# A change to a kernel

A Trainium2 kernel in raw Bass. Each change is traced through the code before it is run; then its result is given, and at the end why.

## The inputs

From the reference program:

~~~python
D_MODEL = 1024
BATCH = 1
SEQ = 512
DEPTH = 1
D_MIX = D_MODEL
D_ATTN = D_MIX // 2
D_LRU = D_MIX - D_ATTN
HEAD_DIM = 64
N_ATTN_HEADS = D_ATTN // HEAD_DIM
N_LRU_BLOCKS = 8
LRU_BLOCK = D_LRU // N_LRU_BLOCKS
CONV_WIDTH = 4
LRU_C = 8.0
Q_BLOCK = 128
N_GROUPS = 4
EXPERTS_PER_GROUP = 4
N_EXPERTS = N_GROUPS * EXPERTS_PER_GROUP
TOP_K_IN_GROUP = 2
D_EXPERT = D_MODEL // 2
LN_EPS = 1e-5
RMS_EPS = 1e-6
NEG_INF = -1e30
DEEPNORM_ALPHA = (2.0 * DEPTH) ** 0.25
DEEPNORM_BETA = (8.0 * DEPTH) ** -0.25
D_IN = 3 * D_ATTN + N_ATTN_HEADS + 2 * D_LRU
_first_inputs = first_inputs
_narrow_inputs = first_inputs
GRID_W = 64
CTX_LEN = 256
NA_HEADS = 8
NA_WIN_R = 8
NA_WIN_C = 16
GQA_HEADS = 8
GQA_KV_HEADS = 2
ROPE_THETA = 10000.0
N_EXPERTS_2 = 32
TOP_K = 4
D_FF = D_MODEL
SWIGLU_LIMIT = 7.0
SWIGLU_ALPHA = 1.702
EXPERT_BLOCK = 128
NORM_EPS = 1e-6
NA_WIDTH = NA_HEADS * HEAD_DIM
GQA_WIDTH = GQA_HEADS * HEAD_DIM
GQA_KV_WIDTH = GQA_KV_HEADS * HEAD_DIM
def setup_inputs(seed=0):
    out = dict(first_inputs(seed))
    for name, value in second_inputs(seed + 1).items():
        if name != "x":
            out[name + "_2"] = value
    return out
def setup_inputs(seed=0):
    import zlib
    import numpy as np
    out = dict(_drawn_inputs(seed))
    spreads = {}
    factors = {'ctx_2': 6.953,
     'c_ctx_2': 2.818,
     'b_mod_2': 8.0,
     'g_pre_mix_2': 8.0,
     'g_post_mix_2': 8.0,
     'g_pre_ffn_2': 8.0,
     'g_post_ffn_2': 28.038,
     'rpb_2': 51.382,
     'g_qnorm_2': 8.0,
     'g_knorm_2': 8.0,
     'b_router_2': 47.466,
     'b_gu_2': 43.319,
     'b_dn_2': 64.0}
    for name, (base, spread) in spreads.items():
        noise = np.random.default_rng([zlib.crc32(name.encode()), seed]).standard_normal(out[name].shape)
        drawn = base * np.exp(spread * noise) if base else spread * noise
        out[name] = __import__('jax').numpy.asarray(drawn.astype(out[name].dtype))
    for name, factor in factors.items():
        out[name] = (out[name] * factor).astype(out[name].dtype)
    return out
~~~

## The kernel

This version passes the check below. Parts that the changes do not touch are left out, as marked.

~~~python
from collections import namedtuple
from contextlib import ExitStack, contextmanager
import concourse.bass as bass
from concourse import mybir
F32 = mybir.dt.float32
F32R = mybir.dt.float32r
I32 = mybir.dt.int32
U32 = mybir.dt.uint32
ALU = mybir.AluOpType
ACT = mybir.ActivationFunctionType
AX = mybir.AxisListType
P = 128
D = 1024
KD = D // P
T = 512
TT = T // P
CTX = 256
TC = CTX // P
HD = 64
NH = 8
DA = 512
# ... lines 22 to 24 left out
HI_SLOTS = 3
# ... lines 26 to 45 left out
    before = nc.snapshot_sems()
# ... lines 47 to 62 left out
    s.after, s.offset, s.ahead, s.ahead_landed = after, offset, 0, ()
    s.raw = pieces([k.ring[:, i, :] for i in range(slots)], split)
    s.lo = pieces([k.ring_lo[:, i, :] for i in range(slots)], split)
    s.hi = pieces([k.hi_ring[:, i, :] for i in range(HI_SLOTS)] + list(more_hi), split)
# ... lines 67 to 74 left out
    dst = s.raw[c % slots]
    if len(src.shape) == 3:
        dst = dst.rearrange("p (a b) -> p a b", a=src.shape[1])
# ... lines 78 to 113 left out
def chunk_halves(pe, k, s, c, width, per=0, j=0):
    pe.wait_ge(s.lo_made, per * j + c + 1)
    hi = s.hi[c % len(s.hi)].rearrange("p (a b) -> p a b", b=width)
    lo = s.lo[c % len(s.lo)].rearrange("p (a b) -> p a b", b=width)
    return hi, lo
NBIAS = 6 * KD
COLUMNS = {}
def column_rows(a):
    rows = [("conv_w", a["conv_w"].rearrange("o w (j p) -> (o w j) p", p=P)),
            ("conv_b", a["conv_b"].rearrange("o (j p) -> (o j) p", p=P)),
            ("b_rg", a["b_rg"].rearrange("o (j p) -> (o j) p", p=P)),
            ("b_ig", a["b_ig"].rearrange("o (j p) -> (o j) p", p=P)),
            ("lam", a["lru_lambda"].rearrange("o (j p) -> (o j) p", p=P)),
            ("g_lru", a["g_lru"].rearrange("o (j p) -> (o j) p", p=P)),
# ... lines 128 to 133 left out
    at = 0
# ... lines 135 to 139 left out
    at = COLUMNS[name][0] + j
# ... lines 141 to 144 left out
class Modulation:
# ... lines 146 to 158 left out
    def load(self, pool, c):
        slot, n = self.place[c], self.use(c)
        if n:
            pool.wait_ge(self.s.acc, [b for b in range(c) if self.place[b] == slot][-1] + 1)
        _, w, _, piece = self.jobs[c // KD][0:4]
# ... lines 164 to 179 left out
    def sum(self, k, pe, jobs):
        for i in jobs:
            pe.wait_ge(self.s.acc, KD * (i + 1))
            if i >= 2:
                pe.wait_ge(self.s.reduced, i - 1)
            for kd in range(KD):
                bank = k.psum[:, self.pairs[i % 2] + kd // 4, P * (kd % 4):P * (kd % 4) + P]
                ins = pe.transpose(bank, self.acc[i % NACC][:, kd * P:(kd + 1) * P], k.ident[:])
            ins.then_inc(self.s.summed, 1)
    def put(self, k, dve, jobs):
        for i in jobs:
# ... lines 191 to 193 left out
            pair = k.psum[:, self.pairs[i % 2]:self.pairs[i % 2] + 2, :].rearrange("p b (m n) -> p (b m) n", n=P)
# ... lines 195 to 210 left out
    def copy_rows(self, k, act):
        n = len(self.jobs)
        act.wait_ge(self.s.rows_turned, 1)
        act.activation(k.arena[0:n * KD, ROWS_AT:ROWS_AT + P], k.psum[0:n * KD, 6, 0:P], ACT.Copy).then_inc(self.s.rows_made, 1)
    def store_rows(self, k, sp):
        for i, job in enumerate(self.jobs):
            k.mod_stores += 1
            sp.dma_start(job[7].rearrange("o (k p) -> (o k) p", p=P),
                         k.arena[i * KD:(i + 1) * KD, ROWS_AT:ROWS_AT + P]).then_inc(k.mod_stored, 16)
ZEROS_AT = 24596
DECAY_AT = 3
def first_in(nc, k, a, xn, u, chunks, whole, ada, acc, later, held):
    rows, nrows = column_rows(a)
    outs = [(n, use, i) for n, ch in enumerate(chunks) for use in ch["uses"]
            for i in range(TT if use["kind"] == "T" else 2)]
    after = [sum(o[0] <= n for o in outs) for n in range(len(chunks))]
    at = k.small
# ... lines 228 to 234 left out
    turned, bias_turned = k.psum[:, 0, 0:nrows], k.psum[:, 1, 0:2 * NBIAS]
    direct = [k.psum[:, i, 0:KD] for i in range(2)]
    zeros = k.arena[0:1, ZEROS_AT:ZEROS_AT + RPB_PAD]
    PAIRS, TURN = (2, 4), (6, 7, 2, 3, 4, 5, 6, 7)
    with stage(nc) as ctx:
        s = sems(nc, ctx, "in1", "loaded", "made", "cols_turned", "copied", "sig", "done", "silu", "zero", "padded", "ready",
# ... lines 241 to 280 left out
        def _(pool):
            link = chain(pool, s.done)
            link(pool.memset(k.ident[:], 0.0))
            pool.affine_select(out=k.ident[:], in_=k.ident[:], compare_op=ALU.not_equal, fill=1.0, base=0,
                               pattern=[[-1, P]], channel_multiplier=1).then_inc(s.made, 1)
# ... lines 286 to 305 left out
            for c in range(len(mod.place)):
                if c == mod.early:
                    pool.wait_ge(s.turned, KD)
                mod.load(pool, c)
        @block.tensor
        def _(pe):
# ... lines 312 to 325 left out
            def turn_x(i):
                for t in range(TT):
                    ins = pe.transpose(k.psum[:, TURN[i], t * P:(t + 1) * P], xn[:, t, i * P:(i + 1) * P], k.ident[:])
                ins.then_inc(s.turned, 1)
            pe.wait_ge(s.loaded, 16 * (len(rows) + 2))
            pe.wait_ge(s.made, 1)
# ... lines 332 to 345 left out
            for kk in range(KD):
                if kk < 2:
                    pe.wait_ge(s.whole, kk + 1)
# ... lines 349 to 380 left out
        def _(act):
# ... lines 382 to 386 left out
            act.activation(k.silu[:], k.cols[:, COLUMNS["c1"][0]:COLUMNS["c1"][0] + 3 * KD], ACT.Sigmoid).then_inc(s.sig, 1)
# ... lines 388 to 393 left out
            for i in range(KD):
                act.wait_ge(s.turned, i + 1)
                if i >= 2:
                    act.wait_ge(s.u_lo, i - 1)
                act.activation(whole[i % 2], k.psum[:, TURN[i], :], ACT.Identity, bias=k.mod["sh1"][:, i:i + 1],
                               scale=k.mod["sc1"][:, i:i + 1]).then_inc(s.whole, 1)
                act.wait_ge(s.whole, i + 1)
                act.activation(u[0][:, i, :], whole[i % 2], ACT.Copy).then_inc(s.u_hi, 1)
# ... lines 402 to 415 left out
        def _(dve):
# ... lines 417 to 437 left out
            def put(i, name, extra):
                pair = k.psum[:, PAIRS[i]:PAIRS[i] + 2, :].rearrange("p b (m n) -> p (b m) n", n=P)
                dve.wait_ge(s.summed, i + 1)
                dve.tensor_reduce(total[i], pair, AX.X, ALU.add).then_inc(s.reduced, 1)
# ... lines 442 to 457 left out
            dve.tensor_copy(k.cols[:], turned).then_inc(s.copied, 1)
# ... lines 459 to 466 left out
            for t in range(TT):
                dve.tensor_scalar(xn[:, t, :], k.x[:, t, :], aggr[:, t, 0:1], rstd[:, t:t + 1],
                                  ALU.subtract, ALU.mult).then_inc(s.normed, 1)
# ... lines 470 to 479 left out
            for i in range(KD):
                dve.wait_ge(s.u_hi, i + 1)
                dve.tensor_tensor(u[1][:, i, :], whole[i % 2], u[0][:, i, :].bitcast(F32), ALU.subtract).then_inc(s.u_lo, 1)
# ... lines 483 to 494 left out
def normalise(nc, k, name, src, ntt, width, dst, centre, eps, gain=None, bias=None, store=None, gate=None):
    halves = width // 512
    with stage(nc) as ctx:
        s = sems(nc, ctx, name, "rows", "chain", "ready", "root", "done", "stored")
        at = k.small
# ... lines 500 to 584 left out
def gates_and_lru(nc, k, a, u, z, rest, small, cumulate, xb, gb, xc, r, ig, gl, out, fixed, mod_rows, mod):
# ... lines 586 to 588 left out
    with stage(nc) as ctx:
# ... lines 590 to 600 left out
        e, y, y2, log, turned = (small[:, 32 * i:32 * i + 32] for i in range(5))
# ... lines 602 to 606 left out
        def slot(n):
# ... lines 608 to 611 left out
        def _(pool):
# ... lines 613 to 627 left out
            pool.memset(fixed.parts[64:P].bitcast(F32), 0.0).then_inc(s.fixed, 1)
# ... lines 629 to 633 left out
        def _(sp):
# ... lines 635 to 642 left out
            def load_mod(n):
# ... lines 644 to 646 left out
                sp.dma_start(k.ring[:, slot(n), :], a["w_mod_2"][0, kd * P:(kd + 1) * P, c * CHUNK:(c + 1) * CHUNK]
                             ).then_inc(mod_landed[slot(n)], 16)
# ... lines 649 to 657 left out
        def _(dve):
            link = chain(dve, s.chain)
            def convolve(pair):
                for tap in (2, 1, 0):
                    for j in (2 * pair, 2 * pair + 1):
                        if tap == 2:
                            dve.wait_ge(s.taps, j + 1)
                        else:
                            dve.wait_ge(s.conv, 6 * pair + 2 * (2 - tap) + j % 2 - 1)
# ... lines 667 to 679 left out
            dve.wait_ge(s.turned, 1)
            link(dve.tensor_reduce(by_tile(turned), k.psum[:, 7, :].rearrange("p (t g m) -> p t m g", t=TT, g=GROUPS)[:, :, 0:NH, :],
                                   AX.X, ALU.add))
            dve.scalar_tensor_tensor(out=e, in0=turned, scalar=-1.0, in1=turned, op0=ALU.mult, op1=ALU.max).then_inc(s.absolute, 1)
# ... lines 684 to 688 left out
            for group in range(3):
                dve.tensor_tensor(padded[:, :, 32 * group:32 * group + NH], by_tile(turned), by_tile(log),
                                  ALU.subtract).then_inc(s.logged, 1)
# ... lines 692 to 705 left out
            dve.tensor_tensor(rest, summed, fixed.parts[0:NF].bitcast(F32), ALU.subtract).then_inc(s.part_rest, 1)
# ... lines 707 to 713 left out
        def _(pe):
            def modulate(n):
                c, kd = mod_chunks[n]
                if n >= 2:
                    pe.wait_ge(mod_landed[slot(n)], 16 * ((n - 2) // MOD_SLOTS + 1))
# ... lines 719 to 749 left out
            ins.then_inc(s.turned, 1)
# ... lines 751 to 761 left out
        def _(act):
# ... lines 763 to 795 left out
            act.activation(fixed.parts[0:NF], summed, ACT.Copy).then_inc(s.part_hi, 1)
# ... lines 797 to 800 left out
            act.activation(fixed.parts[32:32 + NH], rest[32:32 + NH], ACT.Copy).then_inc(s.part_hi, 1)
# ... lines 802 to 804 left out
            for b in range(CHUNK // 512):
                act.activation(mod_rows[32 * b:32 * b + 2, 0:512], k.psum[32 * b:32 * b + 2, 4, :], ACT.Copy)
            act.wait_ge(s.mod_used, len(mod_chunks))
            for b in (0, 1):
                act.activation(mod_rows[32 * b:32 * b + 2, 512:1024], k.psum[32 * b:32 * b + 2, 5, :], ACT.Copy)
def attend(nc, k, name, spec, probs, turned, make, first=(), ahead=()):
# ... lines 811 to 820 stand in the diff
        return (u - 4) // 2, (u - 4) % 2
    def leaving(u):
        return (u - 8) // TILES if u >= 8 and u % TILES == 0 and u < NU + 5 else None
    at, m = {}, len(first)
    for u in range(STEPS):
        if 2 <= u <= NU + 1:
            for i in range(len(parts(u - 2))):
                at["p", u - 2, i] = m
                m += 1
# ... lines 830 to 839 stand in the diff
                 "split", "mixed", "out_hi", "out_lo")
        hooks = make(nc, ctx)
        neg_max, total, inverse = k.small[:, 0:2], k.small[:, 8:12], k.small[:, 16:20]
        block = ctx.enter_context(nc.Block())
        load_ahead(nc, k, block, name, ahead)
# ... lines 845 to 848 left out
        def bank(m, n):
            return k.psum[:, 4 + m % 2, 0:n]
        @block.gpsimd
        def _(pool):
            hooks.pool(pool)
# ... lines 854 to 861 stand in the diff
            def score(u):
                h, t = u // TILES, u % TILES
                if t == 0:
                    hooks.queries_ready(pe, h)
                if u in needed:
                    pe.wait_ge(s.split, needed[u])
                if u == 0 and first:
                    pe.wait_ge(s.split, len(first))
                if u >= 2:
                    pe.wait_ge(s.exp_done, u - 1)
                for cols, lhs, rhs, start, stop in spec.products(h, t):
                    ins = pe.matmul(logits[:, u % 2, cols], lhs, rhs, start=start, stop=stop)
                ins.then_inc(s.scored, 1)
            def turn_probs(u):
                pe.wait_ge(s.scaled, u + 1)
                for i, (g0, g1) in enumerate(parts(u)):
                    fill(at["p", u, i], [probs[u % 3][:, g * P:(g + 1) * P] for g in range(g0, g1)])
            def mix(pair, half):
# ... lines 880 to 886 stand in the diff
                        pe.wait_ge(s.out_hi, h - 1)
                        if spec.splits:
                            pe.wait_ge(s.out_lo, h - 1)
                entries = spec.mix(h, pair % 2)
                middle = (len(entries) + 1) // 2
# ... lines 892 to 897 stand in the diff
                    ins = pe.matmul(dst, v_lo, p_hi, start=False, stop=n == len(entries) - 1)
                ins.then_inc(s.mixed, 1)
            for m, group in enumerate(first):
                fill(m, group["src"])
            for u in range(STEPS):
                if u < NU:
                    score(u)
                if 2 <= u <= NU + 1:
# ... lines 906 to 908 left out
                for i, group in enumerate(spec.late.get(u, ())):
                    fill(at["l", u, i], group["src"])
        @block.scalar
        def _(act):
            def rounded(m, dst, src):
                act.wait_ge(s.turned, m + 1)
                act.activation(dst, src, ACT.Copy).then_inc(s.rounded, 1)
            def exp(u):
                act.wait_ge(s.max_ready, u + 1)
                if u >= 3:
                    act.wait_ge(s.turned, at["p", u - 3, len(parts(u - 3)) - 1] + 1)
                if u >= 4:
                    act.wait_ge(s.inverted, u - 3)
                n = spec.n(u % TILES)
# ... lines 923 to 925 left out
            for m, group in enumerate(first):
                rounded(m, group["hi"], bank(m, group["hi"].shape[-1]))
            for u in range(STEPS):
                if 2 <= u <= NU + 1:
                    v = u - 2
                    if v >= 4 and v % 2 == 0:
# ... lines 932 to 938 stand in the diff
                for i, group in enumerate(spec.late.get(u, ())):
                    if group["after"]:
                        act.wait_ge(s.scored, group["after"])
                    rounded(at["l", u, i], group["hi"], bank(at["l", u, i], group["hi"].shape[-1]))
                hooks.act_step(act, u, s)
                if leaving(u) is not None:
                    h = leaving(u)
                    act.wait_ge(s.mixed, 4 * h + 4)
                    dst, rows = spec.out(h)[0], spec.out(h)[2]
                    act.activation(dst, k.psum[rows, 6 + h % 2, :], ACT.Copy).then_inc(s.out_hi, 1)
        @block.vector
        def _(dve):
            def rest(m, dst, src, half):
                dve.wait_ge(s.rounded, m + 1)
                dve.tensor_tensor(dst, src, half.bitcast(F32), ALU.subtract).then_inc(s.split, 1)
            def find_max(u):
                h, t = u // TILES, u % TILES
                dve.wait_ge(s.scored, u + 1)
                if spec.bias is not None:
                    part, bias = spec.bias(logits[:, u % 2, :], h, t)
# ... lines 959 to 962 left out
                dve.tensor_reduce(neg_max[:, u % 2:u % 2 + 1], logits[:, u % 2, 0:spec.n(t)], AX.X, ALU.max,
# ... lines 964 to 969 left out
            def scale(u):
                part = probs[u % 3][:, 0:spec.n(u % TILES)]
# ... lines 972 to 974 left out
            for m, group in enumerate(first):
                rows = group["rows"]
                rest(m, group["lo"], k.psum[rows, 4 + m % 2, 0:group["lo"].shape[-1]], group["hi"][rows])
            for u in range(STEPS):
                if u < NU:
                    find_max(u)
                if 1 <= u <= NU:
                    invert(u - 1)
                    scale(u - 1)
                if 2 <= u <= NU + 1:
# ... lines 985 to 990 stand in the diff
                    m, rows = at["l", u, i], group["rows"]
                    rest(m, group["lo"], k.psum[rows, 4 + m % 2, 0:group["lo"].shape[-1]], group["hi"][rows])
                hooks.dve_step(dve, u, s)
                if spec.splits and leaving(u - 1) is not None:
                    h = leaving(u - 1)
                    out_hi, out_lo, rows = spec.out(h)
                    dve.wait_ge(s.out_hi, h + 1)
                    dve.tensor_tensor(out_lo, k.psum[rows, 6 + h % 2, :], out_hi.bitcast(F32), ALU.subtract).then_inc(s.out_lo, 1)
def forgetting_attention(nc, k, a, q, kf, v, o, fixed, mod_rows, bias_rows, following, raw):
    keys = k.ring_lo[:, 0:2, :].rearrange("p a n -> p (a n)").rearrange("p (s j n) -> p s j n", s=2, j=4)
    k_hi, k_lo = keys[:, 0], keys[:, 1]
    values = k.ring_lo[:, 2:4, :].rearrange("p a n -> p (a n)").rearrange("p (s b n) -> p s b n", s=2, b=TT)
    v_hi, v_lo = values[:, 0], values[:, 1]
    padded = fixed.padded
    probs, turned = probabilities(k)
# ... lines 1006 to 1011 stand in the diff
        q_hi, q_lo = padded[:, h % 2, 0, t * P:n], padded[:, h % 2, 1, t * P:n]
        key_hi, key_lo = k_hi[:, h // 2, 0:n], k_lo[:, h // 2, 0:n]
        return [(cols, fixed.neg[:, h, :], fixed.parts[:, 0:n], True, False), (cols, q_hi, key_hi, False, False),
                (cols, q_lo, key_hi, False, False), (cols, q_hi, key_lo, False, False),
                (last, fixed.ident, fixed.causal, False, True)]
    def mix(h, pair):
        cols = slice(P * (h // 2), P * (h // 2) + P)
        return [(v_hi[:, b, cols], v_lo[:, b, cols], b, int(b > 2 * pair), 2) for b in range(2 * pair + 2)]
    def out(h):
        rows = slice(HD * (h % 2), HD * (h % 2) + HD)
        return o[rows, h // 2, :], None, rows
    spec.products, spec.mix, spec.out = products, mix, out
    def make(nc, ctx):
        s = sems(nc, ctx, "fap", "k_hi", "k_lo", "v_hi", "v_lo", "q_hi", "q_lo", "rows_loaded", "gain_loaded", "row",
                 "rows_made", "rows_stored", "w_landed")
        hooks = Parts()
        def halves(h, which):
            rows = slice(HD * (h % 2), HD * (h % 2) + HD)
            return padded[rows, h % 2, which, :], q[rows, h // 2, :]
# ... lines 1031 to 1074 left out
        def q_lo(dve, h):
            dve.wait_ge(s.q_hi, h + 1)
            dst, src = halves(h, 1)
            dve.tensor_tensor(dst, src, halves(h, 0)[0].bitcast(F32), ALU.subtract).then_inc(s.q_lo, 1)
        def key_hi(act, j):
            act.activation(k_hi[:, j, :], kf[:, j, :], ACT.Copy).then_inc(s.k_hi, 1)
        def key_lo(dve, j):
            dve.wait_ge(s.k_hi, j + 1)
            dve.tensor_tensor(k_lo[:, j, :], kf[:, j, :], k_hi[:, j, :].bitcast(F32), ALU.subtract).then_inc(s.k_lo, 1)
        def value_hi(act, i):
            act.activation(v_hi[:, 2 * i:2 * i + 2, :], v[:, 2 * i:2 * i + 2, :], ACT.Copy).then_inc(s.v_hi, 1)
        def value_lo(dve, i):
            dve.wait_ge(s.v_hi, i + 1)
            dve.tensor_tensor(v_lo[:, 2 * i:2 * i + 2, :], v[:, 2 * i:2 * i + 2, :],
                              v_hi[:, 2 * i:2 * i + 2, :].bitcast(F32), ALU.subtract).then_inc(s.v_lo, 1)
# ... lines 1090 to 1118 left out
        hooks.values_ready = lambda pe: pe.wait_ge(s.v_lo, 2)
        return hooks
    attend(nc, k, "fa", spec, probs, turned, make)
def block_one_mixer(nc, k, a):
# ... lines 1123 to 1131 left out
    arena = k.arena
# ... lines 1133 to 1136 left out
    def area(first, n, cols, dtype=F32):
# ... lines 1138 to 1144 left out
    def put_f(dst, j0, offset=0, scale=1.0):
# ... lines 1146 to 1167 left out
    fixed.parts, fixed.third = tail[:, 1024:1024 + T], k.hi_ring[:, 0, 1024:1024 + T]
# ... lines 1169 to 1177 left out
    halves = [k.hi_ring[:, i, :].rearrange("p (j n) -> p j n", n=T) for i in range(3)] + [area(12288, 4, T, F32R)]
# ... lines 1179 to 1181 left out
    branches.whole = [x[:, j, :] for x in (o, lru) for j in range(4)]
    branches.gain = [col(k, name, j) for name in ("g_attn", "g_lru") for j in range(4)]
    branches.parts = (lru, o)
# ... lines 1185 to 1189 left out
    rows = [k.rows[:, 0, :]] + [k.ring[:, 4 + i // 2, D * (i % 2):D * (i % 2) + D] for i in range(4)]
# ... lines 1191 to 1204 left out
def project_and_normalise(nc, k, name, first, mixed, weights, tmp, upper, lower, last, rows, routers, xn, u):
    W = sum(ws.shape[1] for ws, _ in routers)
    router, bias = router_weights(k, W), router_bias(k, W)
    at = k.small
# ... lines 1209 to 1212 left out
    hi, lo, raw = weights
    two = lambda t: x_rows(k.psum[:, 2 * (t % 2):2 * (t % 2) + 2, :])
    x_rows = lambda ap: ap.rearrange("p a n -> p (a n)")
    with stage(nc) as ctx:
        s = sems(nc, ctx, name, "rows", "router", "last", "w_hi", "w_lo", "multiplied", "emptied", "chain", "squared1", "inverted1",
# ... lines 1218 to 1221 left out
        def _(sp):
            if first:
                sp.dma_start(k.pair[0:4 * KD, 0, 0:P], first.columns[1]).then_inc(s.columns, 16)
            if last is not None:
                sp.dma_start(raw[3].rearrange("p (a b) -> p a b", a=last.shape[1]), last).then_inc(s.last, 16)
# ... lines 1227 to 1241 left out
        def _(pe):
# ... lines 1243 to 1286 left out
            def turn_tile(t):
# ... lines 1288 to 1293 left out
                ins.then_inc(s.turned, 1)
# ... lines 1295 to 1311 left out
        def _(act):
# ... lines 1313 to 1317 left out
            def put(t):
                act.wait_ge(s.turned, t + 1)
# ... lines 1320 to 1347 left out
            if first:
                for kk in range(KD):
                    if kk % 2 == 0:
                        act.activation(hi[kk // 2], raw[kk // 2], ACT.Copy).then_inc(s.w_hi, 1)
                    act.activation(mixed[0][kk], first.whole[kk], ACT.Copy, scale=first.gain[kk]).then_inc(s.m_hi, 1)
# ... lines 1353 to 1359 left out
            for c in range(upper, 4):
                if c == 3 and last is not None:
                    act.wait_ge(s.last, 16)
                act.activation(hi[c], raw[c], ACT.Copy).then_inc(s.w_hi, 1)
# ... lines 1364 to 1402 left out
        def _(dve):
# ... lines 1404 to 1470 left out
            if first:
                for kk in range(KD):
                    if kk % 2 == 0:
                        c = kk // 2
                        dve.wait_ge(s.w_hi, c + 1)
                        dve.tensor_tensor(lo[c], raw[c], hi[c].bitcast(F32), ALU.subtract).then_inc(s.w_lo, 1)
                    dve.wait_ge(s.m_hi, kk + 1)
                    dve.scalar_tensor_tensor(out=mixed[1][kk], in0=first.whole[kk], scalar=first.gain[kk],
                                             in1=mixed[0][kk].bitcast(F32), op0=ALU.mult, op1=ALU.subtract).then_inc(s.m_lo, 1)
# ... lines 1480 to 1488 left out
            for c in range(lower, 4):
                if c >= upper:
                    dve.wait_ge(s.w_hi, c - upper + 1)
                dve.tensor_tensor(lo[c], raw[c], hi[c].bitcast(F32), ALU.subtract).then_inc(s.w_lo, 1)
# ... lines 1493 to 1504 left out
def route(nc, k, name, experts, top, groups, m):
# ... lines 1506 to 1514 left out
    with stage(nc) as ctx:
# ... lines 1516 to 1519 left out
        at = [0]
# ... lines 1521 to 1626 left out
        def _(dve):
# ... lines 1628 to 1710 left out
            for t in range(TT):
                for r in range(top):
                    pair = t * top + r
# ... lines 1714 to 1738 left out
    rows = w[bass.ds(e, 1)].rearrange(m.row_view, p=P)
# ... lines 1740 to 1744 left out
def experts(nc, k, name, m, ending):
# ... lines 1746 to 1756 left out
    at = [0]
    def take(n, rounded=False, rows=P):
        at[0] += n
        return (k.arena_r if rounded else k.arena)[0:rows, at[0] - n:at[0]]
    def tiles(n, rounded=False):
# ... lines 1762 to 1786 left out
    with stage(nc) as ctx:
# ... lines 1788 to 1794 left out
        PAIRS = (R.max_items - 1) // 2
# ... lines 1796 to 1866 left out
        def _(pe):
# ... lines 1868 to 1884 left out
            def up(p, half, c0, per, j, before=None):
                for i in range(KD // KPC):
# ... lines 1887 to 1895 left out
                    for kk in range(KPC):
                        kd = KPC * i + kk
                        for b in range(BANKS):
                            out = k.psum[:, UP + BANKS * half + b, :]
                            cols = slice(512 * b, 512 * b + 512)
# ... lines 1901 to 2041 left out
        def _(dve):
# ... lines 2043 to 2046 left out
            def lo_x(j, p):
# ... lines 2048 to 2051 left out
                dve.tensor_tensor(part, banks, turned_banks(x_hi[p], KD)[0].bitcast(F32), ALU.subtract).then_inc(s.x_lo, 1)
            def lo_h(j):
                dve.wait_ge(s.h_hi, j + 1)
                part, banks = turned_banks(h_lo, FK)
                dve.tensor_tensor(part, banks, turned_banks(h_hi, FK)[0].bitcast(F32), ALU.subtract).then_inc(s.h_lo, 1)
# ... lines 2057 to 2072 left out
            def silu_up(j, used):
# ... lines 2074 to 2077 left out
                dve.sem_inc(s.h_part, 1)
            dve.sem_inc(ss.chunk_used, FIRST)
            if biased:
# ... lines 2081 to 2087 left out
                dve.tensor_tensor(bias_hl[32:64, :], bias_raw[32:64, :], bias_hl[32:64, :].bitcast(F32),
                                  ALU.subtract).then_inc(s.bias_lo, 1)
# ... lines 2090 to 2145 left out
    at = k.small
# ... lines 2147 to 2158 left out
        for i, (_, kind) in enumerate(con.chunks):
# ... lines 2160 to 2180 left out
        for i, (src, _) in enumerate(con.chunks):
# ... lines 2182 to 2286 left out
def combine_and_store(nc, k, y, gain_dram, gate_dram, out, finished, *rest):
# ... lines 2288 to 2294 left out
    HALF = D // 2
    def sync(sp, chunks):
# ... lines 2297 to 2301 left out
        for t in range(TT):
            for h in range(2):
                cols = slice(HALF * h, HALF * h + HALF)
                sp.wait_ge(s.done, 2 * t + h + 1)
                sp.dma_start(out[t * P:(t + 1) * P, cols], k.x[:, t, cols]).then_inc(s.stored, 16)
# ... lines 2307 to 2322 left out
    def vector(dve):
# ... lines 2324 to 2328 left out
        def apply(t):
# ... lines 2330 to 2332 left out
            for h in range(2):
                x, cols = k.x[:, t, HALF * h:HALF * h + HALF], slice(HALF * h, HALF * h + HALF)
                dve.tensor_tensor(x, x, total[:, t, cols], ALU.add).then_inc(s.done, 1)
# ... lines 2336 to 2348 left out
def context_tiles(k, a):
    c = Parts()
    c.src = a["ctx_2"].rearrange("o (t p) d -> p (o t) d", p=P)
    c.rows = k.arena[:, 16384:16384 + TC * D].rearrange("p (t d) -> p t d", t=TC)
    c.turned = k.arena[:, 19456:19456 + KD * CTX].rearrange("p (k n) -> p k n", k=KD)
# ... lines 2354 to 2357 left out
    KEYS = T + CTX
    ka = k.arena[:, 16384:16384 + 4 * KEYS].rearrange("p (j n) -> p j n", j=4)
    va = k.arena[:, 19456:19456 + (TT + TC) * DA].rearrange("p (t n) -> p t n", t=TT + TC)
# ... lines 2361 to 2386 left out
KV = 128
# ... lines 2388 to 2390 left out
def constants():
# ... lines 2392 to 2396 left out
    sees = [c >= q - 8, c >= q + 8, (c >= q - 8) & (c <= q + 7), c <= q - 9, c >= q + 8, c <= q + 7]
# ... lines 2398 to 2402 left out
    at = k.ring[:, 4:6, :].rearrange("p a n -> p (a n)")
    n = NH * GRID_H * 48
    return at[:, 0:n], at[:, n + P:n + P + 16 * STRIPS]
def bias_table(nc, k, table, copies):
    flat, mask = bias_rows_of(k)
    rows = flat.rearrange("p (m c) -> p m c", c=48)
# ... lines 2409 to 2414 left out
    with stage(nc) as ctx:
        s = sems(nc, ctx, "rpb", "flip", "rounded", "multiplied", "put")
# ... lines 2417 to 2424 left out
        def _(pe):
            pe.wait_ge(s.flip, 2)
            pe.wait_ge(s.rounded, 2)
# ... lines 2428 to 2436 left out
        def _(act):
            act.activation(ident_r, k.ident[:], ACT.Copy).then_inc(s.rounded, 1)
            act.activation(mask_r, mask, ACT.Copy).then_inc(s.rounded, 1)
# ... lines 2440 to 2449 left out
def second_in(nc, k, a, xn, u, chunks, qb, kb, tables, ahead):
# ... lines 2451 to 2456 left out
    after = [sum(o[0] <= n for o in outs) for n in range(len(chunks))]
# ... lines 2458 to 2464 left out
    whole = k.pair
# ... lines 2466 to 2468 left out
    with stage(nc) as ctx:
        s = sems(nc, ctx, "in2", "multiplied", "emptied", "turned", "whole", "u_hi", "u_lo", "rot_loaded", "q_mean", "q_root",
# ... lines 2471 to 2492 left out
        def _(pe):
            def turn_x(i):
                if i >= 2:
                    pe.wait_ge(s.whole, i - 1)
                for t in range(TT):
                    ins = pe.transpose(k.psum[:, 4 + i % 2, t * P:(t + 1) * P], xn[:, t, i * P:(i + 1) * P], k.ident[:])
                ins.then_inc(s.turned, 1)
# ... lines 2500 to 2532 left out
        def _(act):
            def put_x(i):
                act.wait_ge(s.turned, i + 1)
# ... lines 2536 to 2538 left out
                act.activation(out, psum, ACT.Identity, bias=k.mod["sh1_2"][:, i:i + 1],
                               scale=k.mod["sc1_2"][:, i:i + 1]).then_inc(s.whole, 1)
                act.wait_ge(s.whole, i + 1)
                act.activation(u[0][:, i, :], whole[:, i % 2, :], ACT.Copy).then_inc(s.u_hi, 1)
# ... lines 2543 to 2571 left out
        def _(dve):
            link = chain(dve, s.chain)
            def mean_of(src, n, mean, made):
# ... lines 2575 to 2578 left out
                dve.reciprocal(mean, mean).then_inc(made, 1)
# ... lines 2580 to 2600 left out
            for i in range(KD):
                dve.wait_ge(s.u_hi, i + 1)
                dve.tensor_tensor(u[1][:, i, :], whole[:, i % 2, :], u[0][:, i, :].bitcast(F32), ALU.subtract).then_inc(s.u_lo, 1)
            make_lo(dve, k, ss, 1)
            make_lo(dve, k, ss, 2)
            for n in range(len(chunks)):
# ... lines 2607 to 2620 left out
                if n == K_SCALE:
                    dve.wait_ge(s.k_root, 1)
                    scale_heads(kb, 2, k_rstd, g_k, 1.0, 0, TT + TC)
                if n == K_ROTATE:
                    for t in range(TT):
                        rotate(kb, 2, t)
                    dve.sem_inc(s.rotated, 1)
def to_grid(out, psum):
    return (out.rearrange("p (g r c) -> p r g c", g=TT, r=GRID_H), psum.rearrange("p (r g c) -> p r g c", r=GRID_H, g=TT))
def from_grid(out, psum):
# ... lines 2631 to 2638 stand in the diff
    k_hi, k_lo = keys[:, 0], keys[:, 1]
    values = k.ring_lo[:, 3:6, :].rearrange("p a n -> p (a n)").rearrange("p (s b n) -> p s b n", s=2, b=TT + TC)
    v_hi, v_lo = values[:, 0], values[:, 1]
    table = k.arena[:, 10240:10240 + NH * STRIPS * P].rearrange("p (h w n) -> p h w n", h=NH, w=STRIPS)
    padded = k.arena_r[:, 2048:4096].rearrange("p (b s n) -> p b s n", b=2, s=2)
    probs, turned = probabilities(k)
    spec = Parts()
# ... lines 2646 to 2651 stand in the diff
        q_hi, q_lo = padded[:, h % 2, 0, t * P:(t + 1) * P], padded[:, h % 2, 1, t * P:(t + 1) * P]
        pieces = [(0, T, KEYS), (CTX, near[t][0] * P, near[t][0] * P + 2 * P)]
        if len(near[t]) == 3:
            pieces.append((CTX + 2 * P, near[t][2] * P, near[t][2] * P + P))
        made = []
        for at, c0, c1 in pieces:
            cols = slice(at, at + c1 - c0)
            key_hi, key_lo = k_hi[:, h // 2, c0:c1], k_lo[:, h // 2, c0:c1]
            made += [(cols, q_hi, key_hi, True, False), (cols, q_lo, key_hi, False, False), (cols, q_hi, key_lo, False, True)]
        return made
    def bias(logits, h, t):
        part = logits[:, CTX:CTX + len(near[t]) * P].rearrange("p (w n) -> p w n", n=P)
        first, step = [(0, 3), (1, 1), (2, 1), (4, 1)][t]
        return part, table[:, h, first:first + (len(near[t]) - 1) * step + 1:step, :]
    def mix(h, pair):
        cols = slice(P * (h // 2), P * (h // 2) + P)
        tiles = (2 * pair, 2 * pair + 1)
        made = []
        for slot, b in enumerate((TT, TT + 1, *held[pair])):
            sees = [e for e in range(2) if b >= TT or b in near[tiles[e]]]
            made.append((v_hi[:, b, cols], v_lo[:, b, cols], slot, sees[0], sees[-1] + 1))
        return made
    def out(h):
        rows = slice(HD * (h % 2), HD * (h % 2) + HD)
        return oat[0][rows, h // 2, :], oat[1][rows, h // 2, :], rows
    spec.products, spec.bias, spec.mix, spec.out = products, bias, mix, out
    def make(nc, ctx):
        s = sems(nc, ctx, "nap", "zeroed", "k_hi", "k_lo", "v_hi", "v_lo", "q_hi", "q_lo")
        hooks = Parts()
        def halves(h, which):
            rows = slice(HD * (h % 2), HD * (h % 2) + HD)
            return padded[rows, h % 2, which, :], qa[rows, h // 2, :]
        def pool(pool):
            for b in range(2):
                rows = slice(HD * (1 - b), HD * (1 - b) + HD)
                pool.memset(padded[rows, b, :, :].bitcast(F32), 0.0).then_inc(s.zeroed, 1)
        def q_hi(act, h):
            dst, src = halves(h, 0)
            act.activation(dst, src, ACT.Copy).then_inc(s.q_hi, 1)
        def q_lo(dve, h):
            dve.wait_ge(s.q_hi, h + 1)
            dst, src = halves(h, 1)
            dve.tensor_tensor(dst, src, halves(h, 0)[0].bitcast(F32), ALU.subtract).then_inc(s.q_lo, 1)
        def key_hi(act, j):
            act.activation(k_hi[:, j, :], ka[:, j, :], ACT.Copy).then_inc(s.k_hi, 1)
        def key_lo(dve, j):
            dve.wait_ge(s.k_hi, j + 1)
            dve.tensor_tensor(k_lo[:, j, :], ka[:, j, :], k_hi[:, j, :].bitcast(F32), ALU.subtract).then_inc(s.k_lo, 1)
        def value_hi(act, i):
            act.activation(v_hi[:, 2 * i:2 * i + 2, :], va[:, 2 * i:2 * i + 2, :], ACT.Copy).then_inc(s.v_hi, 1)
        def value_lo(dve, i):
            dve.wait_ge(s.v_hi, i + 1)
            dve.tensor_tensor(v_lo[:, 2 * i:2 * i + 2, :], va[:, 2 * i:2 * i + 2, :],
                              v_hi[:, 2 * i:2 * i + 2, :].bitcast(F32), ALU.subtract).then_inc(s.v_lo, 1)
# ... lines 2706 to 2736 left out
        hooks.values_ready = lambda pe: pe.wait_ge(s.v_lo, 3)
        return hooks
    attend(nc, k, "na", spec, probs, turned, make)
def grouped_attention(nc, k, a, qr, kr, kvb, obt):
    KEYS = T + CTX
    k_hi, k_lo = (k.arena_r[:, c:c + 2 * KEYS].rearrange("p (g n) -> p g n", g=2) for c in (10240, 11776))
# ... lines 2743 to 2752 stand in the diff
        dst, rows = queries[:, h % 2, :], slice(HD, P)
        return dict(src=[qr[:, t, h].rearrange("p w d -> p (w d)") for t in range(TT)], hi=dst, lo=dst[rows], rows=rows,
                    by=TT * h, after=TT * (h - 1) if h >= 2 else 0)
    def products(h, t):
        q, g = queries[:, h % 2, t * P:(t + 1) * P], h // 4
        made = []
        for c0, c1 in ((0, 512), (512, KEYS)):
            made += [(slice(c0, c1), q, k_hi[:, g, c0:c1], True, False), (slice(c0, c1), q, k_lo[:, g, c0:c1], False, True)]
# ... lines 2761 to 2768 stand in the diff
    def keys(g):
        made = []
        for b0, b1 in ((0, 4), (4, 6)):
            cols = slice(b0 * P, b1 * P)
            made.append(dict(src=[kr[:, b, g].rearrange("p w d -> p (w d)") for b in range(b0, b1)],
                             hi=k_hi[:, g, cols], lo=k_lo[:, g, cols], rows=slice(0, P), by=4 * TT * g, after=0))
        return made
    spec.products, spec.mix, spec.out = products, mix, out
    spec.late = {TT * h - 3: [asked(h)] for h in range(1, NH)}
    spec.late[6], spec.late[10] = keys(1)[0:1], keys(1)[1:2]
    first = [*keys(0), asked(0)]
    def make(nc, ctx):
        s = sems(nc, ctx, "gqp", "v_hi", "v_lo")
        hooks = Parts()
        def act_step(act, u, main):
            if u < 2:
                act.activation(v_hi[:, :, :, u], v, ACT.Copy).then_inc(s.v_hi, 1)
# ... lines 2786 to 2792 stand in the diff
        hooks.queries_ready = lambda pe, h: None
        hooks.values_ready = lambda pe: pe.wait_ge(s.v_lo, 2)
        return hooks
    attend(nc, k, "gq", spec, probs, turned, make, first=first,
           ahead=[*(column_chunk(a[n][0], 512 * h, 512) for h in range(2) for n in ("w_out_a_2", "w_out_b_2")),
                  *(k.branch_gates[0, 512 * h:512 * h + 512, :].rearrange("(k p) n -> p k n", p=P) for h in range(2))])
def merge(nc, k, branches, gate_b, fourth, zt, following):
    gates = (k.ring[:, 4:6, :].rearrange("p a (k n) -> p (a k) n", n=T), gate_b)
    hi = [k.hi_ring[:, i, :] for i in range(HI_SLOTS)] + [fourth]
    raw, lo = [k.ring[:, i, :] for i in range(4)], [k.ring_lo[:, i, :] for i in range(4)]
    with stage(nc) as ctx:
# ... lines 2804 to 2827 left out
        def _(act):
            def z_hi(f):
                act.wait_ge(s.z, f + 1)
                out, whole = from_grid(zt[0][:, f, :], gates[0][:, f, :])
                act.activation(out, whole, ACT.Copy).then_inc(s.z_hi, 1)
            def next_hi(c):
                act.wait_ge(s.multiplied, 4 * c + 4)
                act.wait_ge(next_landed[c], 16)
                act.activation(hi[c], raw[c], ACT.Copy).then_inc(s.next_hi, 1)
            for c in range(4):
                act.activation(hi[c], raw[c], ACT.Copy).then_inc(s.w_hi, 1)
# ... lines 2839 to 2847 left out
        def _(dve):
            def lower(c):
                dve.wait_ge(s.w_hi, c + 1)
                dve.tensor_tensor(lo[c], raw[c], hi[c].bitcast(F32), ALU.subtract).then_inc(s.w_lo, 1)
# ... lines 2852 to 2861 left out
            def z_lo(f):
                dve.wait_ge(s.z_hi, f + 1)
                out, whole = from_grid(zt[1][:, f, :], gates[0][:, f, :])
# ... lines 2865 to 2889 left out
def block_two_mixer(nc, k, a):
    def area(first, n, cols, dtype=F32):
# ... lines 2892 to 2895 left out
    KEYS = T + CTX
    ka, va, kvb = area(16384, 4, KEYS), area(19456, TT + TC, DA), area(22528, TT + TC, 2 * KV)
    qa, qb = area(0, 4, T), area(2048, TT, DA)
    def use_f(dst, j0, first, uu, tokens, scale=1.0):
# ... lines 2900 to 2944 left out
    rows = [k.arena[:, 20480 + D * i:20480 + D * (i + 1)] for i in range(4)]
# ... lines 2946 to 2951 left out
def block_two_moe(nc, k, a, out):
    k.route.max_items = 47
    w_gu = a["w_gu_2"][0]
    m = Experts(width=1024, experts=32, top=4, gate=(w_gu, 0), up=(w_gu, 1024), down=a["w_dn_2"][0],
                row_view="a (k p) n -> p (a k) n", bias=[a["b_gu_2"][0], a["b_dn_2"][0]], down_bias=2048, swiglu=True,
                whole=(), x=k.xn_dram, y=k.y_dram, context=None, split=2)
# ... lines 2958 to 2960 left out
def program(nc, a, out):
    with ExitStack() as ctx:
# ... lines 2963 to 2969 left out
        k.hi_plain, k.hi_ring = sb_twice("hi_ring", [P, HI_SLOTS, CHUNK])
        k.x = sb("x", [P, TT, D])
        k.ident, k.ones, k.before, k.causal = (sb(n, [P, P]) for n in ("ident", "ones", "before", "causal"))
        k.neg_sel = sb("neg_sel", [P, NH, P])
        k.iota, k.token, k.half_row = sb("iota", [P, P]), sb("token", [P, TT]), sb("half_row", [64, 1])
        k.rows = sb("rows", [P, 2, D])
        k.pair = sb("pair", [P, 2, 512])
        k.small = sb("small", [P, 128])
        k.cols = sb("cols", [P, column_rows(a)[1]])
# ... lines 2979 to 2985 left out
        k.arena, k.arena_r = sb_twice("arena", [P, ARENA])
# ... lines 2987 to 2990 left out
        k.route.last, k.route.weight = sb("last", [P, 1], I32), sb("weight", [P, TT, 4])
# ... lines 2992 to 2997 left out
        k.xn_dram = nc.dram_tensor("xn_dram", (T, D), F32).ap()
        k.y_dram = nc.dram_tensor("y_dram", (4 * T + P, D), F32).ap()
# ... lines 3000 to 3026 left out
~~~

## The check

Each version is built for the chip and then run in the instruction-level simulator with its race detector on. The run must end, and the outputs must be finite and agree with the reference within bounds. A version can fail by a data race, a semaphore race, a deadlock, NaN or inf, wrong values, a read of memory that it has not written, or a refusal by the build. The simulator fills memory that was never written with NaN and refuses most reads of bytes that still belong to an earlier tile.

## Change 1, to the kernel above

~~~diff
--- before.py
+++ after.py
@@ -811,10 +811,12 @@
     HEADS, TILES = NH, TT
     NU = HEADS * TILES
     STEPS = NU + 6
-    hi, lo = turned
+    hi, lo, plain = turned
     def parts(u):
         blocks = spec.n(u % TILES) // P
         return [(g, min(g + 4, blocks)) for g in range(0, blocks, 4)]
+    def whole(g):
+        return g >= spec.whole
     def mixing(u):
         if u < 4 or u > NU + 3:
             return None
@@ -830,10 +832,13 @@
         for i in range(len(spec.late.get(u, ()))):
             at["l", u, i] = m
             m += 1
+    wholes = {at["p", u, i] for u in range(NU) for i, (g0, _) in enumerate(parts(u)) if whole(g0)}
+    def halves(m):
+        return m + 1 - sum(w <= m for w in wholes)
     needed = {}
     for u, groups in spec.late.items():
         for i, group in enumerate(groups):
-            needed[group["by"]] = max(needed.get(group["by"], 0), at["l", u, i] + 1)
+            needed[group["by"]] = max(needed.get(group["by"], 0), halves(at["l", u, i]))
     logits = k.psum[:, 0:4, :].rearrange("p (b a) n -> p b (a n)", b=2)
     with stage(nc) as ctx:
         s = sems(nc, ctx, name, "scored", "biased", "max_ready", "exp_done", "inverted", "scaled", "turned", "rounded",
@@ -854,8 +859,10 @@
         @block.tensor
         def _(pe):
             def fill(m, srcs):
-                if m >= 2:
-                    pe.wait_ge(s.split, m - 1)
+                if m >= 2 and m - 2 in wholes:
+                    pe.wait_ge(s.rounded, m - 1)
+                elif m >= 2:
+                    pe.wait_ge(s.split, halves(m - 2))
                 for i, src in enumerate(srcs):
                     ins = pe.transpose(k.psum[:, 4 + m % 2, i * P:(i + 1) * P], src, k.ident[:])
                 ins.then_inc(s.turned, 1)
@@ -880,7 +887,8 @@
                 h = pair // 2
                 last = 2 * pair + 1
                 if half == 0:
-                    pe.wait_ge(s.split, at["p", last, len(parts(last)) - 1] + 1)
+                    pe.wait_ge(s.split, halves(at["p", last, len(parts(last)) - 1]))
+                    pe.wait_ge(s.rounded, at["p", last, len(parts(last)) - 1] + 1)
                     if pair == 0:
                         hooks.values_ready(pe)
                     if pair % 2 == 0 and h >= 2:
@@ -892,6 +900,9 @@
                 for n in (range(middle) if half == 0 else range(middle, len(entries))):
                     v_hi, v_lo, slot, e0, e1 = entries[n]
                     dst = k.psum[:, 6 + h % 2, 256 * (pair % 2) + e0 * P:256 * (pair % 2) + e1 * P]
+                    if whole(slot):
+                        ins = pe.matmul(dst, v_hi, plain[:, pair % 2, slot, e0 * P:e1 * P], start=n == 0, stop=n == len(entries) - 1)
+                        continue
                     p_hi, p_lo = (x[:, pair % 2, slot, e0 * P:e1 * P] for x in (hi, lo))
                     pe.matmul(dst, v_hi, p_hi, start=n == 0, stop=False)
                     pe.matmul(dst, v_hi, p_lo, start=False, stop=False)
@@ -932,7 +943,7 @@
                         act.wait_ge(s.mixed, v - 2)
                     for i, (g0, g1) in enumerate(parts(v)):
                         m = at["p", v, i]
-                        dst = hi[:, (v // 2) % 2, g0:g1, (v % 2) * P:(v % 2 + 1) * P]
+                        dst = (plain if whole(g0) else hi)[:, (v // 2) % 2, g0:g1, (v % 2) * P:(v % 2 + 1) * P]
                         rounded(m, dst, bank(m, (g1 - g0) * P).rearrange("p (g n) -> p g n", n=P))
                 if u < NU:
                     exp(u)
@@ -985,6 +996,8 @@
                     v = u - 2
                     for i, (g0, g1) in enumerate(parts(v)):
                         m = at["p", v, i]
+                        if whole(g0):
+                            continue
                         dst, half = (x[:, (v // 2) % 2, g0:g1, (v % 2) * P:(v % 2 + 1) * P] for x in (lo, hi))
                         rest(m, dst, bank(m, (g1 - g0) * P).rearrange("p (g n) -> p g n", n=P), half)
                 for i, group in enumerate(spec.late.get(u, ())):
@@ -1006,6 +1019,7 @@
     spec = Parts()
     spec.n = lambda t: (t + 1) * P
     spec.splits, spec.bias, spec.late = False, None, {}
+    spec.whole = SLOTS_OF
     def products(h, t):
         n = (t + 1) * P
         cols, last = slice(0, n), slice(n - P, n)
@@ -2631,8 +2645,9 @@
     return (out.rearrange("p (r g c) -> p g r c", r=GRID_H, g=TT), psum.rearrange("p (g r c) -> p g r c", g=TT, r=GRID_H))
 SLOTS_OF = 6
 def probabilities(k):
-    turned = k.hi_ring.rearrange("p a n -> p (a n)").rearrange("p (s b g n) -> p s b g n", s=2, b=2, g=SLOTS_OF)
-    return [k.rows[:, 0, :], k.rows[:, 1, :], k.pair.rearrange("p a n -> p (a n)")], (turned[:, 0], turned[:, 1])
+    turned, plain = (t.rearrange("p a n -> p (a n)").rearrange("p (s b g n) -> p s b g n", s=2, b=2, g=SLOTS_OF)
+                     for t in (k.hi_ring, k.hi_plain))
+    return [k.rows[:, 0, :], k.rows[:, 1, :], k.pair.rearrange("p a n -> p (a n)")], (turned[:, 0], turned[:, 1], plain[:, 0])
 def neighbour_attention(nc, k, a, qa, ka, va, oat):
     KEYS = T + CTX
     keys = k.ring_lo[:, 0:3, :].rearrange("p a n -> p (a n)").rearrange("p (s j n) -> p s j n", s=2, j=4)
@@ -2646,6 +2661,7 @@
     near = [(0, 1), (0, 1, 2), (2, 3, 1), (2, 3)]
     held = [(0, 1, 2), (2, 3, 1)]
     spec.n = lambda t: CTX + len(near[t]) * P
+    spec.whole = SLOTS_OF
     spec.splits = True
     spec.late = {}
     def products(h, t):
@@ -2743,10 +2759,12 @@
     queries = k.arena_r[:, 13312:13312 + 1024].rearrange("p (b n) -> p b n", b=2)
     values = k.arena_r[:, 0:3072].rearrange("p (s b g w d) -> p s b g w d", s=2, b=TT + TC, g=2, w=2)
     v_hi, v_lo = values[:, 0], values[:, 1]
+    v_whole = k.arena[:, 0:3072].rearrange("p (s b g w d) -> p s b g w d", s=2, b=TT + TC, g=2, w=2)[:, 1]
     v = kvb[:, :, KV:].rearrange("p b (g d) -> p b g d", d=HD)
     probs, turned = probabilities(k)
     spec = Parts()
     spec.n = lambda t: KEYS
+    spec.whole = 4
     spec.splits = True
     spec.bias = None
     def asked(h):
@@ -2761,8 +2779,8 @@
         return made
     def mix(h, pair):
         g = h // 4
-        return [(v_hi[:, b, g].rearrange("p w d -> p (w d)"), v_lo[:, b, g].rearrange("p w d -> p (w d)"), b, 0, 2)
-                for b in range(TT + TC)]
+        return [((v_whole if b >= spec.whole else v_hi)[:, b, g].rearrange("p w d -> p (w d)"),
+                 v_lo[:, b, g].rearrange("p w d -> p (w d)"), b, 0, 2) for b in range(TT + TC)]
     def out(h):
         rows = slice(HD * (h % 2), HD * (h % 2) + HD)
         return obt[0][rows, h // 2, :], obt[1][rows, h // 2, :], rows
@@ -2786,7 +2804,9 @@
         def dve_step(dve, u, main):
             if u < 2:
                 dve.wait_ge(s.v_hi, u + 1)
-                dve.tensor_tensor(v_lo[:, :, :, u], v, v_hi[:, :, :, u].bitcast(F32), ALU.subtract).then_inc(s.v_lo, 1)
+                split = slice(0, spec.whole)
+                dve.tensor_copy(v_whole[:, spec.whole:, :, u], v[:, spec.whole:])
+                dve.tensor_tensor(v_lo[:, split, :, u], v[:, split], v_hi[:, split, :, u].bitcast(F32), ALU.subtract).then_inc(s.v_lo, 1)
         hooks.sync, hooks.pool = None, lambda pool: None
         hooks.act = hooks.dve = lambda eng: None
         hooks.act_step, hooks.dve_step = act_step, dve_step
~~~

### Trace

1. The diff in order.
- `attend` head: unpacks a third view `plain` and adds `whole(g)`.
- After `at`: adds the set `wholes` and `halves(m)`; `needed` now counts through `halves`.
- `fill`: waits on `rounded` or `split` before reusing PSUM bank 4 + m % 2.
- `mix`: waits on `split` through `halves`, plus a new `rounded` wait; whole slots get one matmul from `plain`.
- ACT: the destination is `plain` or `hi`. DVE: whole parts are skipped.
- fa and na: `spec.whole = SLOTS_OF`, which is 6. `probabilities`: adds a view over `k.hi_plain`.
- gq: `spec.whole = 4`, a view `v_whole` in arena columns 1536 to 3071, `mix` chooses `v_whole`, and `dve_step` gains a `tensor_copy` and a narrowed `tensor_tensor`.

2. Which parts are whole? In fa, n(t)/P is 1 to 4, so every g0 is 0. In na, n is 512 or 640, so g0 is 0 or 4. Neither reaches 6, `wholes` is empty, and `halves(m)` equals m + 1. There the old counts return: `fill` waits `split` ≥ m - 1, and `mix` waits the last part's index plus 1. The added `rounded` wait is already implied, because `rest` waits `rounded` ≥ m + 1 before incrementing `split`. In gq, n is 768, parts are (0,4) and (4,6), and every second part is whole.

3. Do the `split` counts match in gq? `first` holds two key groups and one query group, so m = 0, 1, 2. No late group precedes u = 2; `spec.late` has keys 1, 5, 9, ... and 6, 10. Late key 1 (query head 1) therefore gets m = 3. At u = 2, probs 0 get m = 4 and 5 (5 whole). At u = 3, probs 1 get m = 6 and 7 (7 whole).
DVE increments are m = 0, 1, 2, 3, 4, 6. `halves(4)` is 5, `halves(5)` is 6 - 1 = 5, `halves(6)` is 6 and `halves(7)` is 8 - 2 = 6. After m = 6 DVE has made exactly 6 increments, so `mix(0, 0)` waits for the right one.
ACT still increments `rounded` once per m in m order, so ≥ 8 means m = 7 is in `plain`. `needed` for head 1 is `halves(3)` = 4, which is the query's own increment. The last head's late key is 25 and takes the same formula.

4. Can `fill` overwrite a bank still being read? m = 7 uses bank 5; m - 2 = 5 is whole, so PE waits `rounded` ≥ 6, meaning ACT has finished m = 5. DVE skips it, so ACT is the only reader. m = 8 uses bank 4; m - 2 = 6 is split and PE waits `split` ≥ 6. That increment follows DVE's read, which follows ACT's. Around late groups m parity can shift, but the test is by membership of m - 2, so it holds. No same-bank access is left open.

5. Could the fewer DVE increments cause a hang? At u = 4, `mix(0, 0)` needs parts from v = 1, turned at u = 3 and rounded by ACT in its step u = 3. ACT's `mixed` wait for v ≥ 4 is v - 2: at v = 4 it needs 2, both halves of pair 0, issued at u = 4 and 5. ACT reaches v = 4 at u = 6. The placement of `turn_probs` and `mix` inside the PE step is in lines left out, but the diff does not touch it. The new waits name ACT work that the old `split` waits already included, so no new edge closes a cycle.

6. Can `plain` be overwritten while a matmul reads it? The slot is (v // 2) % 2. Pair 2 returns to pair 0's slot at v = 4 after `mixed` ≥ 2. Half 1 covers n = 3, 4, 5, whose last matmul is the whole one; its `ins` carries `mixed`. The TensorE page states that matmuls finish in program order, so that increment covers n = 4 and the split matmuls. The odd v writes other columns of the same pair's slot, after the same wait. At the last pair, v = 30 waits `mixed` ≥ 28, two per pair through pair 13, which owned that slot.

7. Is `plain` the right memory, written before it is read? `k.hi_plain, k.hi_ring = sb_twice("hi_ring", ...)` gives both names, and `k.arena, k.arena_r` show the same fp32, fp32r order. 2 × 2 × 6 × 256 = 6144 = 3 × 2048, the ring's width. `plain[:, 0]` matches `turned[:, 0]`, which is `hi`. ACT writes `plain[:, pair, 4:6, 128 columns]` for v even and odd; PE reads `plain[:, pair, 4 or 5, 0:256]`, so all 256 columns are written. No printed read touches `hi` or `lo` in slots 4 and 5 any more, since `continue` precedes those matmuls.

8. Who writes `v_whole`? `v_whole[:, 4:, :, u]` is [P, 2, 2, 64] and `v[:, 4:]` is the same shape. u = 0 and 1 fill both w copies, so `v_whole[:, b, g]` flattens to 128 columns fully written for b = 4, 5. The bytes are the tail of the old `v_lo` area, which the removed full `v_lo` write covered before. The new `tensor_tensor` takes b = 0 to 3, disjoint from the copy. ACT still writes all six `v_hi` blocks, in the other s half.

9. Is the copy's landing ordered before PE's read? `dve.tensor_copy(...)` carries no increment; the following `tensor_tensor` carries `v_lo`, and PE waits `v_lo` ≥ 2. The Trainium skill's PSUM page says the VectorE queue is strict FIFO and that engine-attached updates fire on completion. Its VectorE page warns that a same-engine read straight after a write may be stale, but the neighbouring `tensor_tensor` reads neither copied byte. The reader is PE, several steps later, behind the later instruction's completion. `mix(0, 0)` is at u = 4. The residual risk is whether the detector demands an increment on the copy itself.

10. Are the new matmuls legal and right in value? Both operands are fp32: `v_whole` from `k.arena`, 128 columns, and `plain`, 256 columns, into 256 fp32 columns of bank 6 + h % 2. n = 0 is a split slot with `start=True`, and n = 5 stops. The group stays contiguous on PE within its columns, and another pair's `start` comes after it, as before. The product v · p in full fp32 replaces three rounded products, so no term is lost. The destination region has no new reader.

11. Weighing: counts, bank reuse, slot reuse, shapes and coverage all close. The riskiest new access is PE's read of `v_whole` after the increment-free copy, closed by `values_ready` waiting `v_lo` ≥ 2 with the increment on the later instruction of the same FIFO engine. The forecast is that the version passes, with a small chance of a reported race there.

Verdict before the run: it passes the check (chance of passing: 86 in 100).

### Result

The version passed the check. It also gave the right result on a Trainium2 chip.

## Why change 1 passed

A near version failed with a semaphore race:

~~~text
SemaphoreRace: PE (I-7200) waits for semaphore $116 na_split >= 2, which can be met by DVE (I-8202) (incremented it to 2) and also by DVE (I-8204) (incremented it to 3): on hardware the wait may pass after either.
~~~

From that version to this one:

~~~diff
--- before.py
+++ after.py
@@ -833,8 +833,11 @@
             at["l", u, i] = m
             m += 1
+    wholes = {at["p", u, i] for u in range(NU) for i, (g0, _) in enumerate(parts(u)) if whole(g0)}
+    def halves(m):
+        return m + 1 - sum(w <= m for w in wholes)
     needed = {}
     for u, groups in spec.late.items():
         for i, group in enumerate(groups):
-            needed[group["by"]] = max(needed.get(group["by"], 0), at["l", u, i] + 1)
+            needed[group["by"]] = max(needed.get(group["by"], 0), halves(at["l", u, i]))
     logits = k.psum[:, 0:4, :].rearrange("p (b a) n -> p b (a n)", b=2)
     with stage(nc) as ctx:
@@ -857,6 +860,8 @@
         def _(pe):
             def fill(m, srcs):
-                if m >= 2:
-                    pe.wait_ge(s.split, m - 1)
+                if m >= 2 and m - 2 in wholes:
+                    pe.wait_ge(s.rounded, m - 1)
+                elif m >= 2:
+                    pe.wait_ge(s.split, halves(m - 2))
                 for i, src in enumerate(srcs):
                     ins = pe.transpose(k.psum[:, 4 + m % 2, i * P:(i + 1) * P], src, k.ident[:])
@@ -883,5 +888,6 @@
                 last = 2 * pair + 1
                 if half == 0:
-                    pe.wait_ge(s.split, at["p", last, len(parts(last)) - 1] + 1)
+                    pe.wait_ge(s.split, halves(at["p", last, len(parts(last)) - 1]))
+                    pe.wait_ge(s.rounded, at["p", last, len(parts(last)) - 1] + 1)
                     if pair == 0:
                         hooks.values_ready(pe)
@@ -992,6 +998,4 @@
                         m = at["p", v, i]
                         if whole(g0):
-                            dve.wait_ge(s.rounded, m + 1)
-                            dve.sem_inc(s.split, 1)
                             continue
                         dst, half = (x[:, (v // 2) % 2, g0:g1, (v % 2) * P:(v % 2 + 1) * P] for x in (lo, hi))
@@ -2658,5 +2662,5 @@
     held = [(0, 1, 2), (2, 3, 1)]
     spec.n = lambda t: CTX + len(near[t]) * P
-    spec.whole = 4
+    spec.whole = SLOTS_OF
     spec.splits = True
     spec.late = {}
@@ -2682,5 +2686,5 @@
         for slot, b in enumerate((TT, TT + 1, *held[pair])):
             sees = [e for e in range(2) if b >= TT or b in near[tiles[e]]]
-            made.append(((va if slot >= spec.whole else v_hi)[:, b, cols], v_lo[:, b, cols], slot, sees[0], sees[-1] + 1))
+            made.append((v_hi[:, b, cols], v_lo[:, b, cols], slot, sees[0], sees[-1] + 1))
         return made
     def out(h):
~~~

The easiest break is the count on `split`: a whole part has no DVE subtraction, yet PE must know when its PSUM bank is free.

The near version raised the count with `dve.wait_ge(s.rounded, m + 1)` and a bare `dve.sem_inc(s.split, 1)`. In neighbour attention with `spec.whole = 4`, tile 0 gives m = 0, tile 1 gives m = 1 and 2 (2 whole), and tile 2 starts at m = 3. So `fill(3)` waited `split` >= 2, which is the message's value. The pair is likely the subtraction for m = 1 (to 2) and the bare increment for m = 2 (to 3). The message gives the rule: either may meet the wait. The Trainium skill's PSUM page gives the mechanism: a sequencer-only increment does not wait for the engine's instruction to finish. `fill(3)` could then overwrite bank 5 while the m = 1 subtraction still reads it; that damage was not run.

Here every printed increment of `split` sits on a `tensor_tensor` in `rest`. `halves` leaves whole parts out of the count, and `fill` waits `s.rounded` when `m - 2 in wholes`, an increment carried by ACT's copy. `mix` waits `s.rounded` too. Neighbour attention now has `spec.whole = SLOTS_OF`, so `wholes` is empty there.

The trace in hindsight. Steps 3 and 4 decided it: they matched the `split` count to real DVE increments and closed bank reuse by `rounded`. They did not ask whether each increment is attached to an engine instruction, which is what the near version got wrong.

Step 7 is false as worded: "No printed read touches `hi` or `lo` in slots 4 and 5 any more". In neighbour attention `whole(4)` is 4 >= 6, false, and its five entries include slot 4, so `mix` still reads both there. It is true of grouped attention.

Step 3's "No late group precedes u = 2" is false too: `spec.late` has key 1, and that group gets m = 3 before the parts of u = 2, as the step's own next sentence says. Its counts are right.

Step 7's ring width and the fp32 type of `hi_plain` rest on left-out definitions, as does step 5's placement of `turn_probs` and `mix`. The result settles step 9's doubt: the simulator accepted the increment-free copy, and the chip run gave right values.

To carry over. When a change removes an engine's work on some parts, check that each increment a remaining wait does not count is ordered after that wait or after the increments it counts, and that a skipped part's bank is released by the engine that still reads it.
